# A change to a kernel

A Trainium2 kernel in raw Bass. Each change is traced through the code before it is run; then its result is given, and at the end why.

## The inputs

From the reference program:

~~~python
D_MODEL = 2048
BATCH = 1
SEQ = 256
DEPTH = 2
N_A_LAYERS = DEPTH // 2
N_B_LAYERS = DEPTH - N_A_LAYERS
Q_BLOCK = 128
ROPE_THETA = 10000.0
NORM_EPS = 1e-6
MLA_HEADS = 12
MLA_NOPE_DIM = 128
MLA_ROPE_DIM = 64
MLA_V_DIM = 128
Q_LORA_RANK = 512
KV_LORA_RANK = 512
DIFF_HEADS = 6
DIFF_HEAD_DIM = 128
DIFF_V_DIM = 2 * DIFF_HEAD_DIM
MEM_TOKENS = 256
MEM_HEADS = 4
MEM_HEAD_DIM = 128
D_FF = 5632
CONV_WIDTH = 3
A_IN_WIDTH = Q_LORA_RANK + KV_LORA_RANK + MLA_ROPE_DIM + MEM_HEADS * MEM_HEAD_DIM
B_IN_WIDTH = DIFF_HEADS * 2 * DIFF_HEAD_DIM + MEM_HEADS * MEM_HEAD_DIM
A_OUT_WIDTH = MLA_HEADS * MLA_V_DIM + MEM_HEADS * MEM_HEAD_DIM
B_OUT_WIDTH = DIFF_HEADS * DIFF_V_DIM + MEM_HEADS * MEM_HEAD_DIM
SHARED_KV_WIDTH = DIFF_HEADS * (2 * DIFF_HEAD_DIM + DIFF_V_DIM)
kernel_name = 'hybrid_mla_diffattn_yoco_convffn'
~~~

The reference program's inputs, by name, type and shape:

~~~text
x: float32 [1, 256, 2048]
mem: float32 [1, 256, 2048]
positions: int32 [1, 256]
a_attn_norm_pre: float32 [1, 2048]
a_w_in: float32 [1, 2048, 1600]
a_q_norm: float32 [1, 512]
a_w_uq: float32 [1, 512, 2304]
a_kv_norm: float32 [1, 512]
a_w_ukv: float32 [1, 512, 3072]
a_mem_norm: float32 [1, 2048]
a_w_mem_kv: float32 [1, 2048, 1024]
a_w_o: float32 [1, 2048, 2048]
a_attn_norm_post: float32 [1, 2048]
shared_kv_norm: float32 [2048]
shared_w_kv: float32 [2048, 3072]
b_attn_norm_pre: float32 [1, 2048]
b_w_in: float32 [1, 2048, 2048]
b_lambda_q1: float32 [1, 128]
b_lambda_k1: float32 [1, 128]
b_lambda_q2: float32 [1, 128]
b_lambda_k2: float32 [1, 128]
b_subln: float32 [1, 256]
b_mem_norm: float32 [1, 2048]
b_w_mem_kv: float32 [1, 2048, 1024]
b_w_o: float32 [1, 2048, 2048]
b_attn_norm_post: float32 [1, 2048]
ffn_norm_pre: float32 [2, 2048]
ffn_w_in: float32 [2, 2048, 11264]
ffn_conv_w: float32 [2, 3, 11264]
ffn_conv_b: float32 [2, 11264]
ffn_w_out: float32 [2, 5632, 2048]
ffn_norm_post: float32 [2, 2048]
~~~

## The kernel

This version passes the check below. Parts that the changes do not touch are left out, as marked.

~~~python
import math
from contextlib import ExitStack
import numpy as np
import concourse.bass as bass
from concourse import mybir
P = 128
F32 = mybir.dt.float32
F32R = mybir.dt.float32r
BF16 = mybir.dt.bfloat16
I32 = mybir.dt.int32
ALU = mybir.AluOpType
ACT = mybir.ActivationFunctionType
AX = mybir.AxisListType.X
S = 256
M = 256
TT = S // P
D = 2048
KC = D // P
# ... lines 19 to 60 left out
FFN_PIECES = ((0, 0, 1024), (0, 1024, 1536), (1, 0, 256), (1, 256, 512), (1, 512, 1024),
              (0, 1536, 2048), (1, 1024, 2048))
SKV_PIECES = ((0, 0, 1024), (1, 0, 512), (1, 512, 1024), (0, 1024, 2048), (1, 1024, 2048))
PIECES_IN0, PIECES_SKV = 0, len(FFN_PIECES)
PIECES_IN1 = PIECES_SKV + len(SKV_PIECES)
PIECES_OUT = PIECES_IN1 + len(FFN_PIECES)
# ... lines 67 to 97 left out
def program(nc, x_in, mem_in, positions, inv_freq, w, vec, out):
    with ExitStack() as ctx:
        sem = lambda name: ctx.enter_context(nc.semaphore(name))
# ... lines 101 to 105 left out
        x = at("x", [P, TT, D], F32, X0)
# ... lines 107 to 111 left out
        y_f = at("y_f", [P, TT, D], F32, XT0)
        gain_f = at("gain_f", [P, D], F32, XT0 + 16 * KB)
# ... lines 114 to 117 left out
        mem = at("mem", [P, 2, D], F32, H0 + 64 * KB)
# ... lines 119 to 149 left out
        gain_ob = at("gain_ob", [P, D], F32, H0)
        probs = at("probs", [P, 2, 2, 512], F32, H0 + 12 * KB)
        pT = at("pT", [P, 2, 512], F32, H0 + 20 * KB)
        y_o = at("y_o", [P, TT, D], F32, H0 + 24 * KB)
        gain_o = at("gain_o", [P, D], F32, H0 + 80 * KB)
# ... lines 155 to 163 left out
        ident = at("ident", [P, P], F32, m + 512)
        diag = at("diag", [P, TT, P], F32, m + 1024)
        rstd_row = at("rstd_row", [P, S], F32, m + 1024)
# ... lines 167 to 176 left out
        rstd = at("rstd", [P, TT], F32, m + 4544)
# ... lines 178 to 182 left out
        ones = at("ones", [P, P], F32, m + 4704)
# ... lines 184 to 197 left out
        ps = ctx.enter_context(nc.psum_tensor("ps", [P, 8, 512], F32))
# ... lines 199 to 216 left out
        consts_ready = sem("consts_ready")
        pool_step = sem("pool_step")
        tr_ready = sem("tr_ready")
        tr_copied = sem("tr_copied")
        tr_hi = sem("tr_hi")
        tr_lo = sem("tr_lo")
        sq_ready = sem("sq_ready")
# ... lines 224 to 226 left out
        diag_ready = sem("diag_ready")
# ... lines 228 to 342 left out
        def _(pool):
            nc.gpsimd.memset(eps[:, :], EPS).then_inc(eps_ready, 1)
            nc.gpsimd.memset(ident[:, :], 0.0).then_inc(pool_step, 1)
# ... lines 346 to 348 left out
            for t, ready in ((ident, ident_ready), (ident_b, consts_ready)):
# ... lines 350 to 355 left out
            nc.gpsimd.memset(ones[:, :], 1.0).then_inc(consts_ready, 1)
# ... lines 357 to 367 left out
        def _(pe):
# ... lines 369 to 372 left out
            def product(s0, steps, tile_no, xhi, xlo, parts, width=512, chunks=2, per=0, i=None,
# ... lines 374 to 381 left out
                for k, parts_now in turns:
# ... lines 383 to 390 left out
                    for c in range(chunks):
# ... lines 392 to 396 left out
                        for mode, bank, o0, on, tok, cols in parts_now:
                            rows = RD if bank >= 4 else P
                            dst = ps[0:rows, bank if bank >= 4 else pair + bank, o0:o0 + on]
                            first = n_ch == 0 and bank not in seen
                            seen.add(bank)
# ... lines 402 to 465 left out
                         (lambda a, k=k: a[:, k * P:(k + 1) * P])) for k in range(4)]
            def kv_parts():
                ks = [("T", 0, 256 * h, 256, every,
                       (lambda a, h=h: a[:, 256 * h:256 * h + P])) for h in range(2)]
                pick = lambda a: a.rearrange("p (h n) -> p h n", h=2)[:, :, P:2 * P]
                return ks + [("N", 1, 256 * t, 256, tok_t[t], pick) for t in range(TT)]
            def uq_parts():
                return [("T", k // 2, 256 * (k % 2), 256, every,
                         (lambda a, k=k: a[:, k * P:(k + 1) * P])) for k in range(3)]
            done = {"C": 0, "N": 0}
            items_done = [0]
            def phase_free():
                if done["N"]:
                    pe.wait_ge(tr_lo, done["N"])
                if done["C"]:
                    pe.wait_ge(tr_copied, done["C"])
                if items_done[0]:
                    pe.wait_ge(o_lo, items_done[0])
            def norm_group(src, g, diag=diag, tiles=range(TT)):
                for c in range(2):
                    for t in tiles:
                        f0 = (2 * g + c) * P
                        mm = nc.tensor.matmul(ps[:, 4 + g % 4, 256 * c + P * t:256 * c + P * t + P],
                                              src[:, t, f0:f0 + P], diag[:, t, :],
                                              start=True, stop=True, skip_group_check=True)
                if TT - 1 in tiles:
                    mm.then_inc(tr_ready, 1)
            def norm_transpose(src, chunks, diag_no, diag=diag):
                phase_free()
                pe.wait_ge(diag_ready, diag_no)
                for g in range(chunks // 2):
                    if g >= 4:
                        pe.wait_ge(tr_lo, done["N"] + g - 3)
                    norm_group(src, g, diag)
                done["N"] += chunks // 2
            def plain_transpose(src, g, tiles):
                for c in range(2):
                    for t in tiles:
                        f0, o0 = (2 * g + c) * P, 256 * c + P * t
                        mm = nc.tensor.transpose(ps[:, 4 + g % 4, o0:o0 + P], src[:, t, f0:f0 + P],
                                                 ident[:, :])
                return mm
            def x_transpose(g, tiles):
                return plain_transpose(x, g, tiles)
            def token_row(diag_no):
                pe.wait_ge(diag_ready, diag_no)
                pe.wait_ge(consts_ready, 3)
                nc.tensor.matmul(ps[:, 4, 0:S], ones[:, :],
                                 diag[:, :, :].rearrange("p t n -> p (t n)"), start=True,
                                 stop=True, skip_group_check=True).then_inc(tr_ready, 1)
            def rope_transpose(bank, blocks, rope_no):
                pe.wait_ge(rope_ready, rope_no)
                for k, src in enumerate(blocks):
                    mm = nc.tensor.transpose(ps[:, bank, P * k:P * (k + 1)], src, ident[:, :])
                mm.then_inc(tr_ready, 1)
                done["C"] += 1
            rot = scratch[:, 0].rearrange("p a b -> p (a b)")
            def unrotated_transpose(bank, buffer, rows, raw_no):
                pe.wait_ge(raw_ready, raw_no)
                for t in range(TT):
                    mm = nc.tensor.transpose(ps[:, bank, P * t:P * t + rows],
                                             pe_raw[0:rows, buffer, P * t:P * (t + 1)],
                                             ident[0:rows, 0:rows])
                mm.then_inc(unrotated, 1)
            def attend_a():
                items, n = ITEMS_A, len(ITEMS_A)
                phase_free()
                pe.wait_ge(pair_act, OA_T)
                pe.wait_ge(pair_dve, OA_T)
                def scores(t):
                    kind, h = items[t]
                    if t >= 4:
                        pe.wait_ge(e_ready, t - 3)
                    b = t % 4
                    for q in range(TT):
                        if kind == "mem":
                            mm = nc.tensor.matmul(ps[:, b, 256 * q:256 * q + M],
                                                  qmT_a[:, h, q * P:(q + 1) * P], kmT_a[:, h, :],
                                                  start=q == 0, stop=True, skip_group_check=True)
                            continue
                        nk = (q + 1) * P
                        dst = ps[:, b, P * q:P * q + nk]
                        nc.tensor.matmul(dst, qnT[:, h, q * P:(q + 1) * P], kT_a[:, h, 0:nk],
                                         start=q == 0, stop=False, skip_group_check=True)
                        nc.tensor.matmul(dst, qpT[:, h // 2, q * P:(q + 1) * P],
                                         kpT[:, h % 2, 0:nk], start=False, stop=False,
                                         skip_group_check=True)
                        mm = causal(b, q)
                    mm.then_inc(s_ready, 1)
                def transposes(t):
                    kind, h = items[t]
                    pe.wait_ge(p_ready, t + 1)
                    if t >= 2:
# ... lines 559 to 585 left out
            def causal(bank, q):
                return nc.tensor.matmul(ps[:, bank, P * 2 * q:P * 2 * q + P], ident_b[:, :],
                                        mask_b[:, :], start=False, stop=True,
                                        skip_group_check=True)
            def probs_transpose(kind, src, bank):
# ... lines 591 to 594 left out
                for a, b in moves:
                    mm = nc.tensor.transpose(ps[:, bank, b:b + P], src[:, a:a + P], ident[:, :])
# ... lines 597 to 634 left out
                probs_transpose("diff" if t < BH else "mem", probs_b(t)[:, 0, :], PT_BANK_B)
            def outputs_b(t):
                pe.wait_ge(pT_copied, T0_B + t + 1)
                pe.wait_ge(o_lo, T0_B + t)
                p, dst = pT_b(t), ps[:, OUT_BANK_B, :]
                if t < BH:
                    nc.tensor.matmul(dst[:, 0:VD], p[:, 0:P], v_b[:, 0, t, :], start=True,
                                     stop=True, skip_group_check=True)
                    nc.tensor.matmul(dst[:, VD:2 * VD], p[:, P:2 * P], v_b[:, 0, t, :],
                                     start=False, stop=False, skip_group_check=True)
                    mm = nc.tensor.matmul(dst[:, VD:2 * VD], p[:, 2 * P:3 * P], v_b[:, 1, t, :],
                                          start=False, stop=True, skip_group_check=True)
                else:
                    mm = mem_output(dst, vm_b, t - BH, p)
                mm.then_inc(o_ready, 1)
            def sub_transpose(h, base_n):
                pe.wait_ge(on_scaled, h + 1)
                if h >= 2:
                    pe.wait_ge(tr_lo, base_n + h - 1)
                for c in range(2):
                    for t in range(TT):
                        o0 = 256 * c + P * t
                        mm = nc.tensor.transpose(ps[:, FREE_B[h % 2], o0:o0 + P],
                                                 o_nat[:, h, t, P * c:P * (c + 1)], ident[:, :])
                mm.then_inc(tr_ready, 1)
            def keep_busy(n):
                for _ in range(n):
                    nc.tensor.matmul(ps[:, WARM_BANK, 0:P], ident_b[:, :], ident_b[:, :], start=True,
                                     stop=True, skip_group_check=True)
            pe.wait_ge(consts_ready, 1)
            keep_busy(14)
            pe.wait_ge(gains_landed, 16)
            pe.wait_ge(ident_ready, 1)
            nc.tensor.transpose(ps[:, 3, 0:N_GAIN], gain_rows[0:N_GAIN, :],
                                ident[0:N_GAIN, 0:N_GAIN]).then_inc(tr_ready, 1)
            def mem_group(g):
                pe.wait_ge(mem_landed[MEM_PIECE_OF[g]], 16)
                if g >= 4:
                    pe.wait_ge(tr_lo, g - 3)
                plain_transpose(mem, g, range(TT)).then_inc(tr_ready, 1)
            def after_first(k):
                if k + MEM_AHEAD < DSTEPS:
                    mem_group(k + MEM_AHEAD)
                if k == DSTEPS - 2:
                    pe.wait_ge(tr_lo, 5)
                    token_row(1)
            def conv_transposes(k):
                if k == DSTEPS // 2:
                    pe.wait_ge(conv_landed, 16)
                    pe.wait_ge(tr_lo, DSTEPS)
                    for layer in range(2):
                        for j in range(4):
                            mm = nc.tensor.transpose(ps[:, 5 + layer, 88 * j:88 * (j + 1)],
                                                     conv_rows[:, layer, j, :],
                                                     ident[0:2 * FC, 0:2 * FC])
                        mm.then_inc(tr_ready, 1)
            keep_busy(10)
            mem_group(0)
            keep_busy(24)
            product(MEMA, DSTEPS, MEMA_T, mT_hi, mT_lo, kv_parts(),
                    late=[(k, None, tr_lo, k + 1) for k in range(DSTEPS)], after=after_first,
                    between=lambda k: k == 0 and mem_group(1))
            product(MEMA + DSTEPS, DSTEPS, MEMA_T + 1, mT_hi, mT_lo, kv_parts(),
                    after=conv_transposes)
            done["N"], done["C"] = DSTEPS, 4
            product(MEMB, DSTEPS, MEMB_T, mT_hi, mT_lo, kv_parts())
            phase_free()
            for t in range(TT):
                pe.wait_ge(x_landed[t], 16)
            base_n = done["N"]
            def x_group(g):
                if g >= 4:
                    pe.wait_ge(tr_lo, base_n + g - 3)
                x_transpose(g, range(TT)).then_inc(tr_ready, 1)
            product(MEMB + DSTEPS, DSTEPS, MEMB_T + 1, mT_hi, mT_lo, kv_parts(), after=x_group)
            done["N"] += DSTEPS
            product(QLAT, DSTEPS, QLAT_T, xT_hi, xT_lo, n_parts(),
                    late=[(k, None, tr_lo, base_n + k + 1) for k in range(DSTEPS)])
            kpe_parts = [("T", 7, 0, 256, every, (lambda a: a[:, LORA:KVW]))]
            product(KVLAT, KC, KVLAT_T, xT_hi, xT_lo, n_parts() + kpe_parts, width=KVW, chunks=1)
            norm_transpose(lat[:, 0], 4, 2)
            product(QMEM, DSTEPS, QMEM_T, xT_hi, xT_lo, t_parts(),
                    after=lambda k: k == 1 and unrotated_transpose(6, 0, RD, 1))
            norm_transpose(lat[:, 1], 4, 3, diag_kv)
            rope_transpose(6, [rot[:, P * t:P * (t + 1)] for t in range(TT)], 1)
            qpe_blocks = [rot[:, P * t:P * (t + 1)] for t in range(TT)]
            for j in range(6):
                product(UQ + j * LSTEPS, LSTEPS, UQ_T + j, latq_hi, latq_lo, uq_parts(), width=384,
                        after=lambda k: k == 0 and j > 0 and
                        unrotated_transpose(7, (j - 1) % 2, P, 1 + j))
# ... lines 725 to 740 left out
                    for j in range(2):
                        product(s0 + j * steps, steps, t0 + j, xhi, xlo, n_parts(),
                                per=2 * steps, i=i, per_t=2, late=late if j == 0 else (),
                                first_chunk=first_chunk, hold=HOLD if j == 1 else 0)
            h_count = [0]
            def ffn_in(s_in, t_in, pieces, diag_no):
                phase_free()
                pe.wait_ge(x_piece, pieces + 1)
                base_n = done["N"]
                done["N"] += DSTEPS + 1
                done["C"] += 1
                def first_group(t):
                    for c in range(2):
                        mm = nc.tensor.transpose(ps[:, 4 + t, P * c:P * (c + 1)],
                                                 x[:, t, P * c:P * (c + 1)], ident[:, :])
                    mm.then_inc(tr_ready, 1)
                def group(g, tiles):
                    for c in range(2):
                        for t in tiles:
                            f0, o0 = (2 * g + c) * P, 256 * c + P * t
                            mm = nc.tensor.transpose(ps[:, FFN_BANK[g], o0:o0 + P],
                                                     x[:, t, f0:f0 + P], ident[:, :])
                    return mm
                first_group(0)
                group(1, [0])
                group(2, [0])
                pe.wait_ge(x_piece, pieces + 3)
                first_group(1)
                tiles = lambda j, **kw: merged_product(s_in + j * DSTEPS, t_in + j, 4 * (j % 2), **kw)
                def second_group(k):
                    if k == 0:
                        pe.wait_ge(x_piece, pieces + 4)
                        group(1, [1]).then_inc(tr_ready, 1)
                def between(k):
                    if k == 0:
                        pe.wait_ge(x_piece, pieces + 5)
                        group(2, [1]).then_inc(tr_ready, 1)
                        pe.wait_ge(tr_lo, base_n + 1)
                        group(3, range(TT)).then_inc(tr_ready, 1)
                    if k == 2:
                        pe.wait_ge(x_piece, pieces + len(FFN_PIECES))
                    if 2 <= k < 6:
                        pe.wait_ge(tr_lo, base_n + k)
                        group(2 + k, range(TT)).then_inc(tr_ready, 1)
                    if k == DSTEPS - 2:
                        token_row(diag_no)
                pe.wait_ge(pair_act, t_in)
                pe.wait_ge(pair_dve, t_in)
                tiles(0, early=[(k, tr_hi, base_n + k + 2) for k in range(DSTEPS)],
                      late=[(k, tr_lo, base_n + k + 2) for k in range(DSTEPS)], after=between,
                      halfway=second_group)
                pe.wait_ge(tr_copied, done["C"])
                with pe.Fori(0, FJ - 1) as i:
                    for j in (1, 2):
                        tiles(j, per=2 * DSTEPS, i=i, per_t=2)
                tiles(2 * FJ - 1)
                h_count[0] += FJ
                pe.wait_ge(h_lo, h_count[0] - 1)
            pe.wait_ge(o_lo, items_done[0] - 2)
            wide_product(OA, OA_T, DSTEPS, xT_hi, xT_lo, [(DSTEPS - 1, None, o_lo, items_done[0])])
            ffn_in(IN0, IN0_T, PIECES_IN0, 4)
            def skv_transposes(k, part):
                if part == 1 and k == FSTEPS - 2:
                    phase_free()
                    pe.wait_ge(x_piece, PIECES_SKV + 1)
                    for g in range(4):
                        x_transpose(g, [0]).then_inc(tr_ready, 1)
            for j in range(4):
                product(OUT0 + j * FSTEPS, FSTEPS, OUT0_T + j, hT_hi, hT_lo, n_parts(),
                        late=[(FSTEPS - 2, None, h_lo, h_count[0])] if j == 0 else (),
                        hold=HOLD if j % 2 else 0, turn_done=skv_transposes if j == 3 else None)
            skv_n = done["N"]
            done["N"] += 12
            def skv_groups(k, part):
                if part == 0 and k in (LEAD - 2, LEAD - 1):
                    a = k - LEAD + 2
                    pe.wait_ge(x_piece, PIECES_SKV + 2 + a)
                    for g in (2 * a, 2 * a + 1):
                        x_transpose(g, [1]).then_inc(tr_ready, 1)
                if part == 1 and k < LEAD:
                    if k == 0:
                        pe.wait_ge(x_piece, PIECES_SKV + len(SKV_PIECES))
                    x_transpose(4 + k, range(TT)).then_inc(tr_ready, 1)
            kb_blocks = [rot[:, 512 * t + P * g:512 * t + P * (g + 1)]
                         for g in range(2) for t in range(TT)]
            skv_tile = lambda j, **kw: product(SKV + j * DSTEPS, DSTEPS, SKV_T + j, xbT_hi, xbT_lo,
                                               n_parts(), **kw)
            c0 = groups_before(T_KB, "C")
            skv_tile(0, lead=LEAD, turn_done=skv_groups,
                     late=[(k, 0, tr_lo, skv_n + k + 1) for k in range(LEAD)] +
                     [(k, 1, tr_lo, skv_n + 4 + k + 1) for k in range(LEAD)] +
# ... lines 832 to 927 left out
        def _(act):
# ... lines 929 to 958 left out
            def root(width, t0=0, t1=TT):
                count["std"] += 1
                act.wait_ge(ss_ready, count["std"])
                nc.scalar.activation(nrm[:, 2 + t0:2 + t1], nrm[:, t0:t1], ACT.Sqrt,
                                     bias=eps[:, :], scale=1.0 / width).then_inc(std_ready, 1)
            squared = scratch[:, :, :, :].rearrange("p a b c -> p (a b c)").bitcast(BF16)
            unused = lambda k, n: squared[:, 1024 * k:1024 * k + n]
            def squares(pieces):
                for k, (src, col) in enumerate(pieces):
                    a = nc.scalar.activation(unused(2 * k, src.free_size()), src, ACT.Square,
                                             accum_out=col)
                a.then_inc(sq_ready, 1)
# ... lines 971 to 982 left out
            def copy_transposed(dst, bank):
                count["tr"] += 1
                act.wait_ge(tr_ready, count["tr"])
                nc.scalar.activation(dst, ps[:, bank, 0:dst.free_size()], ACT.Copy)\
                    .then_inc(tr_copied, 1)
# ... lines 988 to 991 left out
            copy_transposed(gcol[:, 0:N_GAIN], 3)
# ... lines 993 to 1000 left out
            for g in range(1, DSTEPS):
                mem_hi(g)
                if g == 4:
# ... lines 1004 to 1007 left out
                    a.then_inc(sq_ready, 1)
                if g == 6:
                    root(D)
                splits_to(MEMA + g + 2)
            copy_transposed(rstd_row[:, :], 4)
# ... lines 1013 to 1024 left out
            act.wait_ge(diag_ready, 1)
# ... lines 1026 to 1034 left out
            for layer in range(2):
                copy_transposed(conv[:, layer].rearrange("p j c -> p (j c)"), 5 + layer)
# ... lines 1037 to 1042 left out
            root(D)
# ... lines 1044 to 1049 left out
            def latent_epilogue(k, t, s_end):
                act.wait_ge(step_used, s_end)
                pr = 2 * (t % 2)
                nc.scalar.activation(lat[:, k, 0, :], ps[:, pr, :], ACT.Copy, scale=rstd[:, 0:1])\
# ... lines 1054 to 1057 left out
                root(LORA)
            def to_turn(dst, src):
                return nc.scalar.activation(dst, src, ACT.Copy).then_inc(raw_ready, 1)
            def raw_epilogue(t, width, s_end):
                act.wait_ge(step_used, s_end)
                pr = 2 * (t % 2)
                for u in range(TT):
                    a = nc.scalar.activation(rawv[:, u, 0:width], ps[:, pr + u, 0:width], ACT.Copy,
                                             scale=rstd[:, u:u + 1])
# ... lines 1067 to 1083 left out
            for j in range(6):
                splits_to(UQ + (j + 1) * LSTEPS + AHEAD)
                if j:
                    copy_transposed(qpT[:, j - 1, :], 4 + (j - 1) % 2)
# ... lines 1088 to 1094 left out
            for j in range(6):
                splits_to(UKV + (j + 1) * LSTEPS + AHEAD)
                if j == 0:
                    copy_transposed(qpT[:, 5, :], 5)
                kv_epilogue(UKV_T + j, kT_a, slice(2 * j, 2 * j + 2), UKV + (j + 1) * LSTEPS)
            def exps(t, kind, bank, dst, scale):
                cuts = ((0, 256), (256, 512)) if kind == "mem" else ((0, P), (P, 3 * P))
                for j in range(2 if kind == "diff" else 1):
                    for q, (a, z) in enumerate(cuts):
                        sc = scale if kind != "mem" else rstd_mem[:, q:q + 1]
                        e = nc.scalar.activation(
                            dst[:, j, a:z], ps[:, bank(t, j), a:z], ACT.Exp, scale=sc,
# ... lines 1107 to 1174 left out
            def wide_epilogue(s0, t0, steps):
# ... lines 1176 to 1186 left out
                def last_tile(t):
                    return nc.scalar.activation(squared[:, 512 * t:512 * (t + 1)],
                                                ps[:, 2 * ((t0 + 3) % 2) + t, :],
                                                ACT.Square, accum_out=ssp[:, t, 3:4])
                count["held"] += 2
                act.wait_ge(first_bank_done, count["held"])
                last_tile(0).then_inc(bank_squared, 1)
                root(D, 0, 1)
                return lambda: last_tile(1).then_inc(pair_act, 1)
            def square_x(t, half, pieces):
                if t == half == 0:
                    act.wait_ge(x_piece, pieces)
                cols = slice(1024 * half, 1024 * (half + 1))
                return nc.scalar.activation(unused(2 * t + half, 1024), x[:, t, cols], ACT.Square,
                                            accum_out=ssp[:, t, half:half + 1])
            def hand_over_to_ffn(last_tile, s_in, gain, pieces):
                splits_to(s_in + 3)
                act.wait_ge(step_used, s_in)
                last_tile()
                root(D, 1, 2)
                reach = {1: 4, 3: 5, 4: 6, 5: 7, 6: 8, 7: 9}
                def first_hi(t):
                    tok = slice(P * t, P * (t + 1))
                    for c in range(2):
                        a = nc.scalar.activation(xT_hi[:, c, tok], ps[:, 4 + t, P * c:P * (c + 1)],
                                                 ACT.Copy, scale=gcol[:, gain + c:gain + c + 1])
                    return a
                def hi(g):
                    for c in range(2):
                        ch = 2 * g + c
                        a = nc.scalar.activation(
                            xT_hi[:, ch, :], ps[:, FFN_BANK[g], 256 * c:256 * c + S], ACT.Copy,
                            scale=gcol[:, gain + ch:gain + ch + 1])
                    return a
                def transposed():
                    count["tr"] += 1
                    act.wait_ge(tr_ready, count["tr"])
                transposed()
                first_hi(0).then_inc(tr_hi, 1)
                for g in range(DSTEPS):
                    transposed()
# ... lines 1228 to 1237 stand in the diff
                    count["tr"] += 1
                    act.wait_ge(tr_ready, count["tr"])
                    tok = slice(0, S) if t is None else slice(P * t, P * (t + 1))
                    src = ps[:, 4 + g % 4, :].rearrange("p (c n) -> p c n", c=2)
                    nc.scalar.activation(xbT_hi[:, 2 * g:2 * g + 2, tok], src[:, :, tok], ACT.Copy)\
                        .then_inc(tr_hi, 1)
                splits_to(SKV + 3)
                hi(0, 0)
                act.wait_ge(step_used, SKV)
                last_tile()
                hi(1, 0)
                root(D, 1, 2)
                hi(2, 0)
                hi(3, 0)
                splits_to(SKV + 4)
                for g in range(4):
                    hi(g, 1)
                for g in range(4, DSTEPS):
                    splits_to(SKV + g + 1)
                    hi(g)
                    a = square_x((g - 4) // 2, g % 2, PIECES_SKV + len(SKV_PIECES))
                a.then_inc(sq_ready, 1)
                root(D)
            def ffn_epilogues(layer, s_in, t_in, g_count):
                splits_to(s_in + CUT)
                def correction(i, j):
                    act.wait_ge(step_used, val(s_in + (j + 1) * DSTEPS, 2 * DSTEPS, i))
                    nc.scalar.activation((u_gate, u_value)[j][:, :, :],
                                         ps[:, 4 * j:4 * j + 4, S:2 * S], ACT.Copy).then_inc(pair_act, 1)
                def first_tap(i, j):
                    act.wait_ge(u_ready, val(2 * g_count + j + 1, 2, i))
                    for m4 in range(4):
                        ch = i * 4 + (m4 + j * FC)
                        a = nc.scalar.activation(
                            scratch[:, j, m4, :], (u_gate, u_value)[j][:, m4, :],
                            ACT.Identity, scale=conv[:, layer, 2, bass.ds(ch, 1)],
                            bias=conv[:, layer, 3, bass.ds(ch, 1)])
                    a.then_inc(tap_ready, 1)
                def gate(i):
                    act.wait_ge(pair_dve, val(t_in + 1, 2, i))
                    nc.scalar.activation(scratch[:, 0], scratch[:, 0],
                                         ACT.Gelu_apprx_tanh).then_inc(gate_ready, 1)
# ... lines 1280 to 1302 left out
            for j in range(BH):
# ... lines 1304 to 1306 left out
                if j:
                    copy_transposed(kT_b[:, 2 * j - 2:2 * j, :].rearrange("p h s -> p (h s)"),
                                    4 + (j - 1) % 2)
                raw_epilogue(SKV_T + j, 256, SKV + (j + 1) * DSTEPS)
            def query_copies(j):
                for q in range(2):
                    h0 = 4 * j + 2 * q
                    copy_transposed(qT_b[:, h0:h0 + 2, :].rearrange("p h s -> p (h s)"), FREE_B[q])
            s2, s3 = BQ + 2 * DSTEPS, BQ + 3 * DSTEPS
            splits_to(BQ + DSTEPS + AHEAD)
            copy_transposed(kT_b[:, 10:12, :].rearrange("p h s -> p (h s)"), 5)
# ... lines 1318 to 1390 left out
            root(D, 1, 2)
        @blk.vector
        def _(dve):
# ... lines 1394 to 1399 left out
            count = {"N": 0, "sq": 0, "std": 0, "gain": 0, "bank": 0}
            def split(s, per=0, i=None):
# ... lines 1402 to 1413 left out
                if i is None and gain_in_split(s):
                    for c in range(2):
# ... lines 1416 to 1418 left out
                        d = nc.vector.scalar_tensor_tensor(
                            out=w_lo[:, s % R, cols], in0=w_raw[:, s % R, cols],
                            scalar=gcol[:, row:row + 1], in1=w_hi[:, s % R, cols].bitcast(F32),
                            op0=ALU.mult, op1=ALU.subtract)
# ... lines 1423 to 1438 left out
            def diagonal(dst, tiles=range(TT)):
                for t in tiles:
                    d = nc.vector.tensor_scalar(dst[:, t, :], ident[:, :], nrm[:, 4 + t:5 + t], None,
                                                ALU.mult)
                d.then_inc(diag_ready, 1)
            def norm(parts, dst=diag):
                count["sq"] += 1
                dve.wait_ge(sq_ready, count["sq"])
# ... lines 1447 to 1449 left out
            def split_transposes(chunks, targets, following=None, start=3):
                for g in range(chunks // 2):
                    count["N"] += 1
                    dve.wait_ge(tr_hi, count["N"])
                    for g0, hi, lo in targets:
                        for c in range(2):
                            ch = 2 * g + c
                            d = nc.vector.scalar_tensor_tensor(
                                out=lo[:, ch, :], in0=ps[:, 4 + g % 4, 256 * c:256 * c + S],
                                scalar=gcol[:, g0 + ch:g0 + ch + 1], in1=hi[:, ch, :].bitcast(F32),
                                op0=ALU.mult, op1=ALU.subtract)
# ... lines 1461 to 1463 left out
            def angles_and_lambda():
                dve.wait_ge(rope_landed, 16 * N_ROPE)
                link(nc.vector.tensor_copy(pos_f[:, :], pos_i[:, :]))
                for t in range(TT):
                    d = nc.vector.tensor_scalar(angle[:, t, :], freq[:, :], pos_f[:, t:t + 1], None,
                                                ALU.mult)
                link(d)
                for k, quarter in ((0, 0.25), (1, 0.0)):
                    d = nc.vector.tensor_scalar(turns[:, k], angle[:, :, :], 1.0 / (2 * math.pi), quarter,
                                                ALU.mult, ALU.add)
# ... lines 1474 to 1476 left out
                for k in range(2):
                    d = nc.vector.scalar_tensor_tensor(
                        out=rope_k[:, k], in0=turns[:, k], scalar=-TWO_PI[0], in1=angle[:, :, :],
                        op0=ALU.mult, op1=ALU.add)
                link(d)
                for part in TWO_PI[1:]:
                    link(nc.vector.scalar_tensor_tensor(
                        out=rope_k[:, :], in0=turns[:, :], scalar=-part, in1=rope_k[:, :],
                        op0=ALU.mult, op1=ALU.add))
# ... lines 1486 to 1489 left out
                link(nc.vector.tensor_tensor(lr[:, :, 0, :], lr[:, :, 0, :], lr[:, :, 1, :], ALU.mult))
# ... lines 1491 to 1502 left out
            for g in range(1, DSTEPS):
                mem_lo(g)
                if g == 4:
                    dve.wait_ge(mem_landed[len(MEM_PIECES) - 1], 16)
                    for t in range(2):
                        nc.vector.tensor_tensor_reduce(
                            out=squared[:, 1024 * t:1024 * (t + 1)], in0=mem[:, t, 1024:2048],
                            in1=mem[:, t, 1024:2048], scale=1.0, scalar=0.0, op0=ALU.mult,
                            op1=ALU.add, accum_out=ssp[:, t, 1:2]).then_inc(sq_dve, 1)
                splits_to(MEMA + g + 2)
                if g == 5:
                    dve.wait_ge(sq_dve, 2)
                    count["sq"] += 1
                    dve.wait_ge(sq_ready, count["sq"])
                    sums(2)
                if g == 6:
# ... lines 1519 to 1521 left out
                    diagonal(diag)
            dve.wait_ge(tr_copied, 1)
            g0 = GAIN_ROWS["subln"]
            link(nc.vector.tensor_scalar(gcol[:, g0:g0 + 2], gcol[:, g0:g0 + 2], 1.0 - LAMBDA_INIT,
                                         None, ALU.mult))
            def mem_k_epilogue(t, kT, heads, s_end):
                dve.wait_ge(step_used, s_end)
                nc.vector.tensor_tensor(kT[:, heads, :],
                                        ps[:, 2 * (t % 2), :].rearrange("p (h m) -> p h m", h=2),
                                        rstd_row[:, :].unsqueeze(1).to_broadcast([P, 2, M]),
                                        ALU.mult).then_inc(pair_dve, 1)
# ... lines 1533 to 1548 left out
            dve.wait_ge(sq_ready, count["sq"])
# ... lines 1550 to 1553 left out
            nc.vector.reciprocal(rstd[:, :], nrm[:, 2:4]).then_inc(rstd_ready, 1)
            dve.wait_ge(rstd_ready, 1)
            link(nc.vector.tensor_scalar(rstd_mem[:, :], rstd[:, :], SCALE_B, None, ALU.mult))
# ... lines 1557 to 1563 left out
            def rotate(semaphore, value, row, width, c0, half, twice=False, src=None):
# ... lines 1565 to 1574 left out
                d = nc.vector.tensor_tensor(tr[:, :, :, a], xs[:, :, :, b], sin, ALU.mult)
                if not twice:
                    d.then_inc(pair_dve, 1)
                nc.vector.tensor_tensor(tr[:, :, :, b], xs[:, :, :, a], sin, ALU.mult)
                nc.vector.tensor_tensor(xr[:, :, :, a], xs[:, :, :, a], cos, ALU.mult)
                link(nc.vector.tensor_tensor(xr[:, :, :, b], xs[:, :, :, b], cos, ALU.mult))
# ... lines 1581 to 1587 left out
            def latent_epilogue(k, t, s_end, dst):
                dve.wait_ge(step_used, s_end)
                nc.vector.tensor_scalar(lat[:, k, 1, :], ps[:, 2 * (t % 2) + 1, :], rstd[:, 1:2], None,
                                        ALU.mult).then_inc(pair_dve, 1)
                norm(1, dst)
            splits_to(KVLAT + AHEAD)
            latent_epilogue(0, QLAT_T, KVLAT, diag)
# ... lines 1595 to 1600 left out
            for t in range(TT):
                d = nc.vector.tensor_scalar(raw[:, P * t:P * t + RD], ps[:, 6, P * t:P * t + RD],
                                            rstd[:, t:t + 1], None, ALU.mult)
# ... lines 1604 to 1616 left out
            def maxima(t, kind, bank, scale):
                m4 = stat[:, t % 4, :]
                if kind == "mem":
                    n = 2
                    d = nc.vector.reduce_max(
                        m4[:, 0:2], ps[:, bank(t, 0), :].rearrange("p (q n) -> p q n", q=2), axis=AX)
                else:
                    n = 4 if kind == "diff" else 2
                    for j in range(n // 2):
                        for q, (a, z) in enumerate(((0, P), (P, 3 * P))):
                            d = nc.vector.reduce_max(m4[:, 2 * j + q:2 * j + q + 1],
                                                     ps[:, bank(t, j), a:z], axis=AX)
                link(d)
                if kind == "mem":
                    nc.vector.scalar_tensor_tensor(
                        out=m4[:, 0:n], in0=m4[:, 0:n], scalar=-1.0, in1=rstd_mem[:, :],
                        op0=ALU.mult, op1=ALU.mult).then_inc(max_ready, 1)
                    return
                nc.vector.tensor_scalar(m4[:, 0:n], m4[:, 0:n], -scale, None, ALU.mult)\
                    .then_inc(max_ready, 1)
            def normalise(t, kind, h, p):
                m4 = stat[:, t % 4, :]
                cuts = ((0, 256), (256, 512)) if kind == "mem" else ((0, P), (P, 3 * P))
                if kind == "diff":
                    link(nc.vector.reciprocal(inv_sum[:, h, :], m4[:, 4:8]))
                    link(nc.vector.scalar_tensor_tensor(
                        out=m4[:, 6:8], in0=inv_sum[:, h, 2:4], scalar=neglam[:, 0:1],
                        in1=m4[:, 4:6], op0=ALU.mult, op1=ALU.mult))
                    for q, (a, z) in enumerate(cuts):
                        d = nc.vector.scalar_tensor_tensor(
                            out=p[:, 0, a:z], in0=p[:, 1, a:z], scalar=m4[:, 6 + q:7 + q],
                            in1=p[:, 0, a:z], op0=ALU.mult, op1=ALU.add)
                else:
                    link(nc.vector.reciprocal(m4[:, 4:6], m4[:, 4:6]))
                    for q, (a, z) in enumerate(cuts):
                        d = nc.vector.tensor_scalar(p[:, 0, a:z], p[:, 0, a:z],
                                                    m4[:, 4 + q:5 + q], None, ALU.mult)
# ... lines 1654 to 1678 left out
            def output_b(t):
                dve.wait_ge(o_hi, T0_B + t + 1)
                src = ps[:, OUT_BANK_B, :]
                if t < BH:
                    for q in range(TT):
                        d = nc.vector.tensor_scalar(
                            o_nat[:, t, q, :], src[:, VD * q:VD * (q + 1)],
                            inv_sum[:, t, q:q + 1], None, ALU.mult)
# ... lines 1687 to 1692 left out
            def sub_scale(h):
                inverse = osum[:, 2, 2 * h:2 * h + 2].unsqueeze(2)
                nc.vector.tensor_tensor(o_nat[:, h], o_nat[:, h],
                                        inverse.to_broadcast([P, TT, VD]), ALU.mult)\
                    .then_inc(on_scaled, 1)
            def sub_lo(h):
                count["N"] += 1
                dve.wait_ge(tr_hi, count["N"])
                for c in range(2):
                    g0 = GAIN_ROWS["subln"] + c
                    d = nc.vector.scalar_tensor_tensor(
                        out=xT_lo[:, 2 * h + c, :], in0=ps[:, FREE_B[h % 2], 256 * c:256 * c + S],
                        scalar=gcol[:, g0:g0 + 1], in1=xT_hi[:, 2 * h + c, :].bitcast(F32),
                        op0=ALU.mult, op1=ALU.subtract)
                d.then_inc(tr_lo, 1)
            attend_a()
            def wide_epilogue(s0, t0, steps, y, gain):
                count["gain"] += 1
                end = s0 + 4 * steps
                for j in range(3):
# ... lines 1713 to 1717 left out
                    nc.vector.tensor_tensor(
                        y[:, :, cols], ps[:, pr:pr + 2, :],
                        gain[:, cols].unsqueeze(1).to_broadcast([P, TT, 512]), ALU.mult)\
                        .then_inc(pair_dve, 1)
                splits_to(end)
                def last_tile(t):
                    return nc.vector.tensor_tensor(y[:, t, 1536:2048],
                                                   ps[:, 2 * ((t0 + 3) % 2) + t, :],
                                                   gain[:, 1536:2048], ALU.mult)
                count["bank"] += 1
                dve.wait_ge(bank_squared, count["bank"])
# ... lines 1729 to 1731 left out
                def piece(t, a, z):
                    cols = slice(a, z)
                    nc.vector.scalar_tensor_tensor(
                        out=x[:, t, cols], in0=y[:, t, cols], scalar=nrm[:, 4 + t:5 + t],
                        in1=x[:, t, cols], op0=ALU.mult, op1=ALU.add).then_inc(x_piece, 1)
# ... lines 1737 to 1740 left out
            def x_statistics(no):
                count["sq"] += 1
                dve.wait_ge(sq_ready, count["sq"])
                sums(2)
                count["std"] += 1
                dve.wait_ge(std_ready, count["std"])
                nc.vector.reciprocal(rstd[:, :], nrm[:, 2:4]).then_inc(rstd_ready, 1)
                dve.wait_ge(rstd_ready, no)
            def hand_over_to_ffn(stage, s_in, t_in, gain, no, copies):
                piece, sum_last, last_tile = stage
                p = FFN_PIECES
                def first_lo(t):
                    tok = slice(P * t, P * (t + 1))
                    for c in range(2):
                        d = nc.vector.scalar_tensor_tensor(
                            out=xT_lo[:, c, tok], in0=ps[:, 4 + t, P * c:P * (c + 1)],
                            scalar=gcol[:, gain + c:gain + c + 1],
                            in1=xT_hi[:, c, tok].bitcast(F32), op0=ALU.mult, op1=ALU.subtract)
                    return d
                def lo(g):
                    for c in range(2):
                        ch = 2 * g + c
                        d = nc.vector.scalar_tensor_tensor(
                            out=xT_lo[:, ch, :], in0=ps[:, FFN_BANK[g], 256 * c:256 * c + S],
                            scalar=gcol[:, gain + ch:gain + ch + 1],
                            in1=xT_hi[:, ch, :].bitcast(F32), op0=ALU.mult, op1=ALU.subtract)
                    return d
                def high_done():
                    count["N"] += 1
                    dve.wait_ge(tr_hi, count["N"])
                piece(*p[0])
                splits_to(s_in + 2)
                piece(*p[1])
                sum_last()
                last_tile()
                inverse_std(1, 2)
                piece(*p[2])
                piece(*p[3])
                high_done()
                first_lo(0).then_inc(tr_lo, 1)
                reach = {1: 3, 2: 4, 3: 5, 4: 6, 5: 7, 6: 8, 7: 9}
                for g in range(DSTEPS):
                    high_done()
                    (lo(g) if g else first_lo(1)).then_inc(tr_lo, 1)
                    if g == 0:
                        piece(*p[4])
                    if g == 2:
                        piece(*p[6])
                    if g in reach:
                        splits_to(s_in + reach[g])
# ... lines 1791 to 1801 stand in the diff
                p = SKV_PIECES
                def lo(g, t=None):
                    count["N"] += 1
                    dve.wait_ge(tr_hi, count["N"])
                    tok = slice(0, S) if t is None else slice(P * t, P * (t + 1))
                    src = ps[:, 4 + g % 4, :].rearrange("p (c n) -> p c n", c=2)
                    ch = slice(2 * g, 2 * g + 2)
                    nc.vector.tensor_tensor(xbT_lo[:, ch, tok], src[:, :, tok],
                                            xbT_hi[:, ch, tok].bitcast(F32), ALU.subtract)\
                        .then_inc(tr_lo, 1)
                piece(*p[0])
                splits_to(SKV + 1)
                lo(0, 0)
                splits_to(SKV + 2)
                sum_last()
                lo(1, 0)
                inverse_std(1, 2)
                splits_to(SKV + 3)
                lo(2, 0)
                piece(*p[1])
                splits_to(SKV + 4)
                lo(3, 0)
                piece(*p[2])
                lo(0, 1)
                lo(1, 1)
                last_tile()
                lo(2, 1)
                lo(3, 1)
                dve.wait_ge(pair_dve, SKV_T)
                piece(*p[3])
                piece(*p[4])
                for g in range(4, DSTEPS):
                    splits_to(SKV + g + 1)
                    lo(g)
                x_statistics(3)
                link(nc.vector.tensor_scalar(rstd_mem[:, :], rstd[:, :], SCALE_B, None, ALU.mult))
            def ffn_epilogues(layer, s_in, t_in, g_count):
                before = linked[0]
                def corrected(i, j):
                    dve.wait_ge(pair_act, val(t_in + j + 1, 2, i))
                    u = (u_gate, u_value)[j]
                    link(nc.vector.tensor_tensor(u[:, :, :], ps[:, 4 * j:4 * j + 4, 0:S], u[:, :, :],
                                                 ALU.add), i * 4)
                    nc.vector.tensor_tensor(u[:, :, :], u[:, :, :],
                                            rstd_row[:, :].unsqueeze(1).to_broadcast([P, 4, S]),
                                            ALU.mult).then_inc(u_ready, 1)
                def other_taps(i, j):
                    dve.wait_ge(tap_ready, val(2 * g_count + j + 1, 2, i))
                    for shift in (1, 2):
                        for m4 in range(4):
# ... lines 1852 to 1854 left out
                            d = nc.vector.scalar_tensor_tensor(
                                out=c, in0=u, scalar=conv[:, layer, 2 - shift, bass.ds(ch, 1)],
                                in1=c, op0=ALU.mult, op1=ALU.add)
# ... lines 1858 to 1860 left out
                def gate_times_value(i):
                    dve.wait_ge(pair_dve, val(t_in + 2, 2, i))
                    dve.wait_ge(gate_ready, val(g_count + 1, 1, i))
                    nc.vector.tensor_tensor(scratch[:, 1], scratch[:, 0], scratch[:, 1], ALU.mult)\
# ... lines 1865 to 1891 left out
            for j in range(BH):
# ... lines 1893 to 1895 left out
                for t in range(TT):
                    nc.vector.tensor_scalar(v_b[:, t, j, :], ps[:, pr + t, 256:512],
                                            rstd[:, t:t + 1], None, ALU.mult)
# ... lines 1899 to 2000 left out
def kernel(**inputs):
# ... lines 2002 to 2023 left out
    out = nc.dram_tensor("out_0", (1, S, D), F32, kind="ExternalOutput").ap()
# ... lines 2025 to 2027 left out
~~~

## The check

Each version is built for the chip and then run in the instruction-level simulator with its race detector on. The run must end, and the outputs must be finite and agree with the reference within bounds. A version can fail by a data race, a semaphore race, a deadlock, NaN or inf, wrong values, a read of memory that it has not written, or a refusal by the build. The simulator fills memory that was never written with NaN and refuses most reads of bytes that still belong to an earlier tile.

## Change 1, to the kernel above

~~~diff
--- before.py
+++ after.py
@@ -1228,10 +1228,12 @@
                     (hi(g) if g else first_hi(1)).then_inc(tr_hi, 1)
                     if g in reach:
                         splits_to(s_in + reach[g])
-                    if g >= 4:
-                        a = square_x((g - 4) // 2, g % 2, pieces + len(FFN_PIECES))
-                a.then_inc(sq_ready, 1)
-                root(D)
+                    if 2 <= g < 6:
+                        a = square_x((g - 2) // 2, g % 2, pieces + len(FFN_PIECES))
+                    if g == 5:
+                        a.then_inc(sq_ready, 1)
+                    if g == 6:
+                        root(D)
                 copy_transposed(rstd_row[:, :], 4)
             def hand_over_to_skv(last_tile):
                 def hi(g, t=None):
@@ -1791,11 +1793,12 @@
                     if g == 1:
                         dve.wait_ge(pair_dve, t_in)
                         piece(*p[5])
-                x_statistics(no)
-                for t in range(TT):
-                    d = nc.vector.tensor_scalar(diag[:, t, :], ident[:, :], rstd[:, t:t + 1], None,
-                                                ALU.mult)
-                d.then_inc(diag_ready, 1)
+                    if g == 6:
+                        x_statistics(no)
+                        for t in range(TT):
+                            d = nc.vector.tensor_scalar(diag[:, t, :], ident[:, :], rstd[:, t:t + 1],
+                                                        None, ALU.mult)
+                        d.then_inc(diag_ready, 1)
                 dve.wait_ge(tr_copied, copies)
             def hand_over_to_skv(stage):
                 piece, sum_last, last_tile = stage
~~~

### Trace

1. The diff, hunk by hunk.
 - ACT, `hand_over_to_ffn`: `square_x` moves from trips g=4..7 to g=2..5. `sq_ready` now increments at g==5 and `root(D)` runs at g==6. Touched: `x`, `squared`, `ssp`, `nrm`, and semaphores `x_piece`, `sq_ready`, `ss_ready`, `std_ready`.
 - DVE, `hand_over_to_ffn`: `x_statistics(no)`, the two `diag` writes and the `diag_ready` increment move from after the loop to trip g==6, so they now precede `high_done()` and `lo(7)`. Touched, among others: `rstd`, `diag` (aliased with `rstd_row` at m+1024), `rstd_ready` and `diag_ready`.

2. Square indices. With `(g - 2) // 2, g % 2`, g=2 gives (0,0), g=3 (0,1), g=4 (1,0) and g=5 (1,1). These are the same four column halves and the same `unused` slots 0..3 as before. Only (0,0) waits, for `x_piece` >= pieces+7. As g=2 comes first, that one wait covers all four.

3. Can ACT at g=2 hang on `x_piece` pieces+7? DVE issues `piece(*p[4])` at g=0, `piece(*p[5])` at g=1 and `piece(*p[6])` at g=2 after `lo(2)`. `lo(2)` needs the `tr_hi` increment of `hi(2)`, which ACT issues before `square_x`. Before p[6], DVE also does `splits_to(s_in + 3)`, while ACT ran `splits_to(s_in + 3)` at its start. The `pair_dve` wait is met by DVE's own `last_tile`. The wait is satisfiable.

4. The statistics exchange at g=6. ACT does `hi(6)`, then `splits_to(s_in + 8)`, then `root(D)`, which waits on `ss_ready`. DVE does `lo(6)`, its own `splits_to(s_in + 8)`, waits `sq_ready` (given at ACT's g=5), runs `sums(2)` and waits `std_ready`. ACT's splits come before its root, so DVE's splits do not depend on the root. PE meanwhile can reach step 5, since `late` wants `tr_lo` base_n+7, which `lo(5)` gives. No cycle appears.

5. `ssp` and `nrm` reuse. The new squares overwrite `ssp[:, t, half]` only after seven x pieces, and those follow `sum_last` and `inverse_std(1, 2)` on DVE. `root(D)` rewrites `nrm[:, 2:4]` after the same point. The pieces that read `nrm[:, 4+t]` have incremented `x_piece` by then, so these bytes are safe.

6. `diag` over `rstd_row`. Earlier readers of `rstd_row` are DVE epilogues of earlier phases, and ACT refills it only through `copy_transposed(rstd_row[:, :], 4)`, after `token_row`. Moving the write by one trip crosses no reader of those bytes.

7. What did the old place of `diag_ready` protect on PE? In `ffn_in`, `between` runs `token_row(diag_no)` at k == DSTEPS-2 = 6. `token_row` waits only for `diag_ready` and `consts_ready`, then writes `ps[:, 4, 0:S]`. Formerly `diag_ready` stood behind `lo(7)`, so every transposed group had been read out of banks 4..7, `hi(7)` included through `tr_hi`. Now it says only that `lo(6)` is done.

8. Which group is last in bank 4? `FFN_BANK` is in an omitted line, so the printed waits must tell.
 - `first_group(0)` and `first_group(1)` use banks 4 and 5.
 - Groups 1 and 2 are written for tile 0 with both of those live and with banks 0..3 belonging to tile 0 of the product. That leaves 6 and 7.
 - Group 3 waits `tr_lo` base_n+1, the release of `first_lo(0)`: bank 4.
 - Group 4 at k=2 waits base_n+2, the release of bank 5. Group 5 waits base_n+3 (`lo(1)`, the holder of 6). Group 6 waits base_n+4 (`lo(2)`, the holder of 7).
 - Group 7 at k=5 waits base_n+5, which is `lo(3)`. Group 3 held bank 4, so group 7 is in bank 4.
 This is an inference from the waits, but they fit only this rotation if each explicit wait is the release of its own bank.

9. Does some other wait hold `token_row` until `lo(7)`? `tr_lo` reaches base_n+1 at `first_lo(0)`, base_n+2 at g=0, base_n+8 at g=6 and base_n+9 at g=7. Step 6's `late` entry asks for base_n+8, which is `lo(6)`. Only step 7's entry asks for base_n+9. `after=between` with k=6 would come ahead of step 7. The body of `merged_product` is omitted, but its printed wait list puts base_n+9 on k=7. The memory phase differs: its `token_row(1)` has an explicit `pe.wait_ge(tr_lo, 5)` in front, releasing bank 4 by itself. `ffn_in` has none.

10. The timeline after the change. PE writes group 7 to bank 4 columns 0..511 after step 5. DVE at g=6 issues the `diag` products and increments `diag_ready`, then goes to `high_done()` and `lo(7)`, reading bank 4. ACT, released from `root(D)`, runs `hi(7)`, also from bank 4. PE, on `diag_ready`, writes `ps[:, 4, 0:S]`, the chunk-14 half that both engines read. Nothing orders this write with either read. The Trainium skill (PSUM) says that TensorE writing a bank and quadrant while ScalarE or VectorE reads it is a `PSUM_COLLISION`, and that engines sharing a bank need a semaphore guard. If the write lands first, chunk 14 is also replaced by the token row.

11. Remaining count check. `tr_ready` is still raised for group 7 before `token_row`, so ACT's counts line up with `copy_transposed(rstd_row[:, :], 4)`. `diag_ready` rises once per call as before.

12. Weighing. The ACT move and the statistics exchange close. The `diag_ready` move removes the only edge between the group-7 readers and `token_row`'s write of bank 4. With the race detector on, the forecast is a data race on PSUM bank 4 in the first `ffn_in`, ahead of any wrong value. The doubt left is the unprinted `FFN_BANK` and the position of `after` in `merged_product`.

Verdict before the run: it fails with a data race (chance of passing: 12 in 100).

### Result

The version failed with a data race.

~~~text
PsumBankConflict: PSUM bank conflict (core 0): PE WRITE(ps) and the earlier Activation READ(ps) both use PSUM bank 4, partitions 0-31, and nothing orders them: the earlier instruction is Activation instruction #361 and engine PE is only synchronized with Activation instructions through #359.
Prior Instruction I-10252 : ACT Activation out=[dt.float32r@xT_50_set+3840:[[8192, 128], [1, 256]]] in=[dt.float32@ps_set+2304:[[4096, 128], [1, 256]], 0, dt.float32@gcol_104_set+95:[[128, 128], [1, 1]], 0] func=ActivationFunctionType.Copy  update:S[tr_hi]++1
Current Instruction I-4576 :  PE Matmult wait:S[consts_ready]>=3 out=[dt.float32@ps_set+2048:[[4096, 128], [1, 256]]] in=[dt.float32@diag_106_set:[[256, 128], [1, 256]], dt.float32@ones_123_set:[[128, 128], [1, 128]]] start_tensor_calc=True stop_tensor_calc=True tile_size=(128, 128) tile_position=(0, 0)  update:S[tr_ready]++1
~~~

## Trying a fix

Step 10 found it: `token_row` writes bank 4 (`ps_set+2048`) while `hi(7)` may still be reading. The Activation line names chunk 15 (`ps_set+2304`, `xT_50_set+3840`), so whole-bank ordering is missing. A PE wait for `lo(7)`, `tr_lo` at `base_n+9`, supplies it and keeps the statistics early.

~~~diff
--- before.py
+++ after.py
@@ -784,4 +784,5 @@
                         group(2 + k, range(TT)).then_inc(tr_ready, 1)
                     if k == DSTEPS - 2:
+                        pe.wait_ge(tr_lo, base_n + DSTEPS + 1)
                         token_row(diag_no)
                 pe.wait_ge(pair_act, t_in)
~~~

`lo(7)` follows `tr_hi` from `hi(7)`, so the one wait orders both engines' reads before the write, in both `ffn_in` calls. Group 7 is issued at k=5, and neither `hi(7)` nor `lo(7)` needs `token_row`; the old `diag_ready` already stood behind both, so a new deadlock is unlikely. The count is 1 + 8 = 9. What remains is a hidden fault behind the first, likely none. Chance of passing: 93 in 100.

The patched version passed the check.

The run confirms that the wait closes the reported conflict without a deadlock; the patched version was not run on a chip. It cures the fault, since `lo(7)` stands behind `hi(7)`. It gives up the overlap of `token_row` with those last reads, while the squares, root and statistics stay early. The lines that call `ffn_in` a second time are left out, so "in both `ffn_in` calls" rests partly on them. The memory phase already has its own wait before `token_row(1)`.

## Why change 1 failed

The rule stands in the message and in the Trainium skill's page on PSUM: two engines in one bank and quadrant need ordering, even at disjoint columns. Before the change, `diag_ready` came after `lo(7)`, which had waited for the `tr_hi` of `hi(7)`, so both readers were finished. That page reports an error and wrong data from such overlap, so a chip is exposed too.

The trace in hindsight. The forecast was right, and steps 7 to 10 decided it. Step 5 has a slip that changes nothing: it says the seven pieces follow `sum_last` and `inverse_std(1, 2)`, but `piece(*p[0])` and `piece(*p[1])` stand before `sum_last()`. The wait for all seven still covers it, since `p[2]` to `p[6]` come after both. Step 8 inferred the bank from waits because `FFN_BANK` is left out; the message confirms bank 4 for chunk 15. It also calls banks 4 and 5 both live when groups 1 and 2 are written for tile 0, but `group(1, [0])` and `group(2, [0])` are issued before `first_group(1)`, so bank 5 is not yet written then; the bank of group 7 does not change. Step 9 guessed the place of `after` in the omitted `merged_product`; the missing order reported fits it. Step 3 relied on an increment by `last_tile` that the printed lines do not show. Step 10 singled out chunk 14, where data could be overwritten; the named pair is the chunk 15 half, at columns the write does not touch. Overwriting of chunk 14 and a clash with `lo(7)` were not shown by a run; the patched version orders both halves and both readers before the write. Which `ffn_in` call failed, the first by step 12, is not printed.

To carry over. When a semaphore increment is moved ahead of other work, such as a loop's last trip, list what its waiter accesses next and check whether that work's accesses to the same PSUM bank and quadrant were ordered only by the old position, disjoint columns included.
